# A change to a kernel

A Trainium2 kernel in Tile. Each change is traced through the code before it is run; then its result is given, and at the end why.

## The inputs

From the reference program:

~~~python
D_MODEL = 1024
BATCH = 1
SEQ = 256
DEPTH = 2
HEAD_DIM = 64
NORM_EPS = 1e-6
GMLP_GROUPS = 8
GMLP_WIDTH = GMLP_GROUPS * HEAD_DIM
GMLP_CHUNK = 128
FOX_HEADS = 8
FOX_WIDTH = FOX_HEADS * HEAD_DIM
FOX_Q_BLOCK = 128
MOBA_HEADS = 8
MOBA_WIDTH = MOBA_HEADS * HEAD_DIM
MOBA_BLOCK = 256
MOBA_TOPK = 3
MOBA_Q_CHUNK = 16
ROPE_THETA = 500000.0
ROPE_DIM = HEAD_DIM // 4
SSM_HEADS = 12
SSM_HEAD_DIM = 64
SSM_WIDTH = SSM_HEADS * SSM_HEAD_DIM
SSM_GROUPS = 2
SSM_STATE = 128
SSM_CONV = 4
SSM_CHUNK = 128
SSM_CONV_DIM = SSM_WIDTH + 2 * SSM_GROUPS * SSM_STATE
N_BRANCH = 4
D_FF = 4 * D_MODEL
IN_SPLITS = (2 * GMLP_WIDTH, 3 * FOX_WIDTH, FOX_HEADS, 3 * MOBA_WIDTH,
             SSM_WIDTH, SSM_CONV_DIM, SSM_HEADS, N_BRANCH * D_MODEL)
IN_COLS = sum(IN_SPLITS)
kernel_name = 'conditioned_hybrid_gmlp_fox_moba_ssd_trunk'
~~~

The reference program's inputs, by name, type and shape:

~~~text
x: float32 [1, 256, 1024]
c: float32 [1, 1024]
ada_w: float32 [2, 1024, 6144]
ada_b: float32 [2, 6144]
norm_mix_w: float32 [2, 1024]
w_in: float32 [2, 1024, 10260]
gmlp_ln_w: float32 [2, 512]
gmlp_ln_b: float32 [2, 512]
gmlp_ws: float32 [2, 8, 128, 128]
gmlp_bs: float32 [2, 8, 128]
fox_f_bias: float32 [2, 8]
ssm_conv_w: float32 [2, 4, 1280]
ssm_conv_b: float32 [2, 1280]
ssm_dt_bias: float32 [2, 12]
ssm_a_log: float32 [2, 12]
ssm_d: float32 [2, 12]
ssm_norm_w: float32 [2, 768]
w_branch_a: float32 [2, 512, 1024]
w_branch_b: float32 [2, 512, 1024]
w_branch_c: float32 [2, 512, 1024]
w_branch_d: float32 [2, 768, 1024]
w_out: float32 [2, 1024, 1024]
norm_mlp_w: float32 [2, 1024]
mlp_w1: float32 [2, 1024, 4096]
mlp_w2: float32 [2, 4096, 1024]
final_norm_w: float32 [1024]
~~~

## The kernel

This version passes the check below. Parts that the changes do not touch are left out, as marked.

~~~python
from contextlib import ExitStack
import concourse.bass as bass
import concourse.tile as tile
from concourse import mybir
from concourse._compat import with_exitstack
F32 = mybir.dt.float32
F32R = mybir.dt.float32r
BF16 = mybir.dt.bfloat16
AF = mybir.ActivationFunctionType
ALU = mybir.AluOpType
AX = mybir.AxisListType
PSUM = bass.MemoryType.PSUM
P = 128
D = 1024
L = 2
NT = 2
KT = 8
EPS = 1e-6
C_U, C_V = 0, 512
C_FQ, C_FK, C_FV, C_FF = 1024, 1536, 2048, 2560
C_MQ, C_MK, C_MV = 2568, 3080, 3592
C_Z, C_DT, C_G = 4104, 6152, 6164
# ... lines 23 to 30 stand in the diff
def trunk_kernel(ctx: ExitStack, tc: tile.TileContext, a: dict, out: bass.AP):
    nc = tc.nc
    v, s, g, te = nc.vector, nc.scalar, nc.gpsimd, nc.tensor
    def pool(name, bufs, space=None):
        kw = {"space": space} if space is not None else {}
        return ctx.enter_context(tc.tile_pool(name=name, bufs=bufs, **kw))
    cp = pool("const", 1)
    rp = pool("ring", 6)
    ap_ = pool("act", 1)
    mp = pool("mix", 1)
    sp = pool("small", 2)
    pg = pool("pg", 4, PSUM)
    px = pool("px", 2, PSUM)
    pt = pool("pt", 2, PSUM)
    def w2(shape, nm, dt=F32, tag="w2"):
        return mp.tile(shape, dt, tag=tag, bufs=4 if tag == "w2" else 2, name=nm)
    def tok(nm):
        return mp.tile([P, 512], F32, tag="tok", bufs=7, name=nm)
    def gps(nm):
        return pg.tile([P, 512], F32, tag="gemm", name=nm)
    def xps(nm):
        return px.tile([P, 512], F32, tag="mx", name=nm)
    def tps(nm):
        return pt.tile([P, 4, P], F32, tag="tp", name=nm)
# ... lines 55 to 60 left out
    mka, mkb = cst[:80, K_MA:K_MA + 1], cst[:80, K_MB:K_MB + 1]
    ind = cst[:80, K_IND:K_IND + 20]
# ... lines 63 to 68 left out
    ones = cp.tile([P, P], F32, name="ones")
# ... lines 70 to 83 left out
    ccol = sp.tile([P, KT], F32, tag="ccol", bufs=1, name="ccol")
    v.tensor_copy(ccol, cps[:, 0, :KT])
    cth = sp.tile([P, KT], F32, tag="cth", bufs=1, name="cth")
    s.activation(cth, ccol, AF.Tanh, scale=0.5)
    csil = cp.tile([P, KT], F32, name="csil")
# ... lines 89 to 146 stand in the diff
        units.append(("w", key, w[:, kt0:kt0 + 2, c0:c0 + 512]))
    def plan_chunk(key, src, c0, nk):
        for k in range(0, nk, 2):
            plan_w(key, src, c0, k)
    def ada_list(l, pairs):
        r = []
        for pair in pairs:
            for k in range(KT):
                for j in pair:
                    r.append(("ada", (l, j, k), a["ada_w"][l, k * P:(k + 1) * P, j * D:(j + 1) * D]))
        return r
    branches = {"a": (0, 4), "d": (3, 6), "b": (1, 4), "c": (2, 4)}
    pend = ada_list(0, ((2,), (3, 4), (5,))) + ada_list(1, ((0, 1), (2,), (3, 4), (5,)))
    for l in range(L):
# ... lines 161 to 172 stand in the diff
        for n in range(1, 4):
            plan_chunk((l, f"z{n}"), wi, C_Z + 512 * n, KT)
        def plan_branch(br):
# ... lines 176 to 181 stand in the diff
        plan_branch("a")
        plan_branch("d")
        for nm, c0 in (("mq", C_MQ), ("mk", C_MK), ("mv", C_MV)):
            plan_chunk((l, nm), wi, c0, KT)
        plan_branch("b")
        plan_branch("c")
        for n in range(2):
            plan_chunk((l, f"o{n}"), a["w_out"][l], 512 * n, KT)
        for b in range(8 + 1):
            if b < 8:
                plan_chunk((l, f"w1{b}"), a["mlp_w1"][l], 512 * b, KT)
            if b > 0:
# ... lines 194 to 207 stand in the diff
    ready, acc = {}, {}
    def ada_step(l, j, k, raw):
        if k == 0:
            acc[l, j] = ap_.tile([P, D], F32, tag="acc", bufs=2, name=f"acc{l}{j}")
            v.tensor_scalar(acc[l, j], raw, csil[:, 0:1], None, op0=ALU.mult)
# ... lines 213 to 226 stand in the diff
                te.matmul(ps, ones, acc[l, j][:, 512 * n:512 * n + 512], start=True, stop=True)
                s.copy(gr[:, 512 * n:512 * n + 512], ps)
            mods[l, j] = gr
            return
        ps = tps(f"ssp{l}{j}").rearrange("p a c -> p (a c)")
        for i in range(4):
            te.matmul(ps[32 * i:32 * i + 32, :], ones[:, 0:32],
                      acc[l, j - 1 + i // 2][:, 512 * (i % 2):512 * (i % 2) + 512], start=True, stop=True)
        rs = w2([P, 512], f"ssr{l}{j}")
        s.copy(rs, ps)
        yield 1
        tp = tps(f"sst{l}{j}")
        for i in range(4):
            te.transpose(tp[:, i, :], rs[:, i * P:(i + 1) * P], ident)
        col = params[l]["col"]
        r0 = R_SS1 if j == 1 else R_SS2
        rn = R_NMIX if j == 1 else R_NMLP
        ab = ap_.tile([P, 16], F32, tag=f"ab{j}", bufs=2, name=f"ab{l}{j}")
        v.tensor_tensor(ab.rearrange("p (q f) -> p q f", q=4),
                        tp.rearrange("p f (q r) -> p q f r", q=4)[:, :, :, 0],
# ... lines 247 to 252 stand in the diff
        st["f"] += 1
        if kind == "ada0":
# ... lines 255 to 260 stand in the diff
            for q in range(4):
                if k + q == 0:
                    v.tensor_scalar(ac, raw[:, q, :], csil[:, 0:1], None, op0=ALU.mult)
                else:
                    v.scalar_tensor_tensor(ac, raw[:, q, :], csil[:, k + q:k + q + 1], ac, op0=ALU.mult, op1=ALU.add)
            return
        raw = rp.tile([P, 1024], F32, tag="raw", bufs=3, name=f"raw{i}")
        if kind == "ada":
            nc.sync.dma_start(raw, src)
# ... lines 270 to 278 stand in the diff
        got = []
        while len(got) < n:
            i = st["c"]
            if units[i][0] == "w":
                assert units[i][1] == key, (units[i][1], key)
                got.append(i)
            st["c"] += 1
        while st["f"] < got[-1] + 1:
# ... lines 287 to 297 stand in the diff
            item[1] = next(item[0])
        except StopIteration:
            running.remove(item)
    def pump():
        for item in list(running):
            item[1] -= 1
            if item[1] < 0 and item in running:
                step(item)
    def drain(gen=None):
        for item in list(running):
            if gen is None or item[0] is gen:
                while item in running:
                    step(item)
    def unit_mms(i, t, ps, xhi, xlo, kt0, first, last):
        hi, lo = ready[i]
        for j in range(2):
            k = kt0 + j
            te.matmul(ps, xhi[:, k, :], hi[:, j * 512:j * 512 + 512], start=first and j == 0, stop=False)
            te.matmul(ps, xhi[:, k, :], lo[:, j * 512:j * 512 + 512], start=False, stop=False)
            te.matmul(ps, xlo[:, k, :], hi[:, j * 512:j * 512 + 512], start=False, stop=last and j == 1)
    def gemm(key, nk, xs, ps=None, start=True, stop=True, tfirst=None, alloc=gps):
        n = nk // 2
        if ps is None:
            ps = [alloc(f"ps_{key[0]}{key[1]}_{t}") for t in range(NT)]
        if tfirst is not None:
            got = take(key, n)
            for t in range(NT):
                for u, i in enumerate(got):
                    unit_mms(i, t, ps[t], xs[t][0], xs[t][1], 2 * u, start and u == 0, stop and u == n - 1)
                    if t == NT - 1:
                        ahead(i)
                    if u == n - 1:
                        tfirst(t, ps)
                    pump()
        else:
            for u in range(n):
                i = take(key, 1)[0]
                ahead(i)
                for t in range(NT):
                    unit_mms(i, t, ps[t], xs[t][0], xs[t][1], 2 * u, start and u == 0, stop and u == n - 1)
                pump()
        return ps
    def rstd(src, scale, n, nm):
        r = sp.tile([P, n], F32, tag="rstd", bufs=4, name=nm)
        g.tensor_scalar(r, src, scale, EPS, op0=ALU.mult, op1=ALU.add)
# ... lines 343 to 345 left out
        xn = mp.tile([P, D], F32, tag="mg", bufs=2, name=f"xn{nm}{t}")
# ... lines 347 to 355 left out
    def norm_T(t, ab, hi, lo, nm, full=None, wait=2):
# ... lines 357 to 359 left out
        yield wait
# ... lines 361 to 376 left out
    def xT_tiles(nm):
        r = []
        for t in range(NT):
            r.append((ap_.tile([P, KT, P], F32R, tag=f"xh{t}", name=f"xh{nm}{t}"),
                      ap_.tile([P, KT, P], F32R, tag=f"xl{t}", name=f"xl{nm}{t}")))
        return r
    def yT_tiles(nm, n, tag):
        return [[mp.tile([P, n, P], F32R, tag=tag, bufs=4, name=f"y{w}{nm}{t}") for w in "hl"] for t in range(NT)]
# ... lines 385 to 387 left out
    def transposes(tk, nm, n=4):
        ps = tps(nm)
# ... lines 390 to 392 left out
    def attention(nm, ys, qT, kT, vt, bias):
        groups = [(0, 0), (1, 0), (1, 1)]
        pn = {}
        def scores(t, b):
            nkb = t + 1
            hpb = 4 // nkb
            w = nkb * P
            for e in range(2):
                h0 = 2 * hpb * b + e
# ... lines 402 to 408 stand in the diff
                    te.matmul(sc[:, i, :], qT[r0:r0 + 64, pr_, t * P:(t + 1) * P], kT[r0:r0 + 64, pr_, 0:w],
                              start=bias is None, stop=False)
                    te.matmul(sc[:, i, w - P:w], identb, maskq, start=False, stop=bias is None or i == hpb - 1)
                nmx = sp.tile([P, 4], F32, tag="nmax", bufs=4, name=f"nm{nn}")
                v.tensor_reduce(nmx[:, 0:hpb], sc, axis=AX.X, op=ALU.max, negate=True)
# ... lines 414 to 421 left out
                pn[t, b, e] = p_
        def decays(t, b):
            nkb = t + 1
            hpb = 4 // nkb
# ... lines 426 to 437 stand in the diff
            yield 1
        for gi, (t, b) in enumerate(groups):
            nkb = t + 1
            hpb = 4 // nkb
# ... lines 442 to 467 left out
    def qk_post(l, nm, part, ps, tT, rot):
        tks = []
        for t in range(NT):
            tk = tok(f"{nm}{part}{l}{t}")
            s.activation(tk, ps[t], AF.Copy, scale=0.125 if part == "q" else 1.0)
            if rot:
                k4 = tk.rearrange("p (h c) -> p h c", h=NH)[:, :, 0:16].rearrange("p h (a f) -> p h a f", a=2)
                ra = w2([P, NH, 2, 8], f"ra{part}{l}{t}")
                rb = w2([P, NH, 2, 8], f"rb{part}{l}{t}")
                cs = rope[:, t, 0, None, :].to_broadcast([P, NH, 16]).rearrange("p h (a f) -> p h a f", a=2)
                sn = rope[:, t, 1, None, :].to_broadcast([P, NH, 16]).rearrange("p h (a f) -> p h a f", a=2)
                v.tensor_tensor(ra, k4, cs, op=ALU.mult)
                v.tensor_tensor(rb, k4[:, :, ::-1, :], sn, op=ALU.mult)
                v.tensor_tensor(k4, ra, rb, op=ALU.add)
            tks.append(tk)
        yield 1
        for t in range(NT):
            tp = transposes(tks[t], f"{nm}{part}t{l}{t}")
            if t == 0:
                v.tensor_copy(tT[:, :, t * P:(t + 1) * P], tp)
            else:
                s.copy(tT[:, :, t * P:(t + 1) * P], tp)
            yield 0
    def qkv(l, nm, hT, rot):
        tr = []
# ... lines 493 to 499 stand in the diff
        for t in range(NT):
            vt.append(tok(f"{nm}v{l}{t}"))
            s.copy(vt[t], ps[t])
        return tr[0], tr[1], vt
    def gmlp(l, ps, ya, marks):
        pr = params[l]
        us, vn = [], []
        for which, lst in ((0, us), (1, vn)):
            for t in range(NT):
                tk = tok(f"{'uv'[which]}{l}{t}")
# ... lines 510 to 512 left out
        for t in range(NT):
            tk = vn[t]
            bs = sp.tile([P, 6], F32, tag="bst", name=f"bst{l}{t}")
            v.bn_stats(bs, tk)
            mv = sp.tile([P, 2], F32, tag="bmv", name=f"bmv{l}{t}")
# ... lines 518 to 525 stand in the diff
            for f in range(4):
                for e in range(2):
                    gi = 2 * f + e
# ... lines 529 to 535 stand in the diff
            yield 1
    def zx_post(l, n, ps, zs, xb):
        tks = []
        for t in range(NT):
            tk = tok(f"zx{l}{n}{t}")
            s.copy(tk, ps[t])
            tks.append(tk)
        yield 1
        for t in range(NT):
            tp = transposes(tks[t], f"zxT{l}{n}{t}")
            for lo_, hi_ in ((0, 2), (2, 4)):
                f0 = 4 * n + lo_
                if f0 < 6:
                    s.copy(zs[:, f0:f0 + 2, t * P:(t + 1) * P], tp[:, lo_:hi_, :])
# ... lines 550 to 559 stand in the diff
            te.matmul(ps[32 * j:32 * j + 32, 0:256], pr["w20"][:, k, :], full[:, k, :], start=k < 4, stop=k >= 4)
        sm = w2([P, 256], f"narr{l}")
        v.tensor_copy(sm, ps[:, 0:256])
        yield 0
        p2 = xps(f"nar2{l}")[:, 0:40].rearrange("p (t c) -> p t c", t=2)
        for t in range(NT):
            te.matmul(p2[:, t, :], sm[:, t * P:(t + 1) * P], sel, start=True, stop=True)
        u = sp.tile([P, 2, 20], F32, tag="n0", bufs=1, name=f"n0{l}")
# ... lines 568 to 576 stand in the diff
                f = f0 + i
                s.activation(cw[:, i, :], xb[:, f, 3:259], AF.Identity,
                             scale=col[:, R_CW + 30 + f:R_CW + 31 + f], bias=col[:, R_CB + f:R_CB + f + 1])
                for j in (2, 1, 0):
                    r = R_CW + 10 * j + f
                    v.scalar_tensor_tensor(cw[:, i, :], xb[:, f, j:j + 256], col[:, r:r + 1], cw[:, i, :],
                                           op0=ALU.mult, op1=ALU.add)
            silu = s.activation(cv[:, f0:f0 + 2, :], cw, AF.Silu)
# ... lines 585 to 593 stand in the diff
        v.tensor_tensor(z, z, e, op=ALU.mult)
        z2 = n
        v.tensor_tensor(z2, z, z, op=ALU.mult)
        q = e
        v.tensor_scalar(q, z2, 1.0 / 17.0, None, op0=ALU.mult)
# ... lines 599 to 627 left out
        for t in range(NT):
            xd = mp.tile([P, SH, 64], F32, tag="xdt", bufs=2, name=f"xdt{l}{t}")
            for h in range(2):
# ... lines 631 to 635 left out
                v.tensor_tensor(xd[:, 8 * h:8 * h + 2 * w, :],
                                tp[:, 0:w, :].rearrange("p f (e c) -> p (f e) c", e=2),
                                dt[:, t, 8 * h:8 * h + 2 * w, None].to_broadcast([P, 2 * w, 64]), op=ALU.mult)
                if h == 1 and t == 0:
# ... lines 640 to 654 stand in the diff
            for t in range(NT):
                te.matmul(cbp[:, gi, t, :], cv[:, 6 + gi, t * P:(t + 1) * P], cv[:, 8 + gi, t * P:(t + 1) * P],
                          start=True, stop=True)
        cb = mp.tile([P, 2, 2, P], F32, tag="cb", bufs=1, name=f"cbs{l}")
# ... lines 659 to 666 left out
        for gi in range(2):
            ps = xps(f"st{l}{gi}")
            te.matmul(ps[:, 0:384], bt[:, gi * P:(gi + 1) * P], xde[gi].rearrange("p h c -> p (h c)"),
                      start=True, stop=True)
            s.copy(state[:, 384 * gi:384 * gi + 384], ps[:, 0:384])
        ssp = sp.tile([P, 6, 2], F32, tag="ssp", bufs=1, name=f"ssp{l}")
# ... lines 673 to 681 stand in the diff
            if i < 6:
                f = i
                gi = f // 3
                rr = rrs[f]
# ... lines 686 to 692 stand in the diff
                    v.tensor_tensor(m[:, t], m[:, t], cb[:, gi, t, None, :].to_broadcast([P, 2, P]), op=ALU.mult)
                ep = xps(f"ea{l}{f}")[:, 0:256].rearrange("p (h c) -> p h c", h=2)
                te.matmul(ep, onesa, rr[:, 1], start=True, stop=True)
                ce = w2([P, 2, P], f"ce{l}{f}", F32, "pT")
                s.activation(ce, ep, AF.Exp)
# ... lines 698 to 715 left out
                v.scalar_tensor_tensor(yd, yd, pr["dcol"][:, f:f + 1],
                                       yp[:, 0:2, :].rearrange("p t c -> p (t c)"), op0=ALU.mult, op1=ALU.add)
# ... lines 718 to 744 left out
    def residual(ps, t, n, gr):
        tm = w2([P, 512], f"rs{gr.name}{t}{n}")
        xs_ = x[t][:, n * 512:n * 512 + 512]
        v.tensor_tensor(tm, gr[:, n * 512:n * 512 + 512], ps, op=ALU.mult)
        v.tensor_tensor(xs_, xs_, tm, op=ALU.add)
    def hidden_post(l, b, pw, hb):
        qs = []
        for t in range(NT):
            q = w2([P, 512], f"rl{l}{b}{t}")
            s.activation(q, pw[t], AF.Relu)
            s.activation(q, q, AF.Square)
            qs.append(q)
        yield 1
        for t in range(NT):
# ... lines 759 to 765 stand in the diff
        xn, r = norm_sum(t, "a0")
        v.tensor_scalar(xn, x[t], r, None, op0=ALU.mult)
        for q in range(2):
            tp = transposes(xn[:, 512 * q:512 * q + 512], f"nt0{t}{q}")
            s.copy(fullp[:, 4 * q:4 * q + 4, t * P:(t + 1) * P], tp)
    ab = ap_.tile([P, 16], F32, tag="ab1", bufs=2, name="ab01")
    def first_h(f):
        col = params[0]["col"]
# ... lines 774 to 789 stand in the diff
    def put(dst, ps_pair):
        dst.append(ps_pair)
    next_h = None
    for l in range(L):
        pr = params[l]
        marks, res = {}, {}
        if l == 0:
# ... lines 797 to 880 stand in the diff
            s.activation(mT[t][0][:, 4 * q:4 * q + 4, :], tp, AF.Copy, scale=0.5)
            v.scalar_tensor_tensor(mT[t][1][:, 4 * q:4 * q + 4, :], tp, 0.5,
                                   mT[t][0][:, 4 * q:4 * q + 4, :].bitcast(F32), op0=ALU.mult, op1=ALU.subtract)
        def merge_gen(t, q):
# ... lines 885 to 900 stand in the diff
            if b < 8:
                if b == 0:
                    pw = gemm((l, "w10"), KT, h2, tfirst=lambda t, ps: None, alloc=xps)
                    drain()
                else:
                    pw = gemm((l, f"w1{b}"), KT, h2, alloc=xps)
# ... lines 907 to 915 stand in the diff
                    for n in range(2):
                        gemm((l, f"w2{p}{n}"), 4, hid[p], ps=[yps[0][n], yps[1][n]], start=p == 0, stop=False)
                else:
                    drain(gen_h)
                    got = take((l, f"w2{p}0"), 2) + take((l, f"w2{p}1"), 2)
                    if l + 1 < L:
                        nh = xT_tiles(f"h{l + 1}")
                        nf = mp.tile([P, KT, 2 * P], F32, tag="s10", bufs=1, name=f"full{l + 1}")
                        next_h = (nh, nf)
                    for t in range(NT):
                        for n in range(2):
                            for u in range(2):
                                unit_mms(got[2 * n + u], t, yps[t][n], hid[p][t][0], hid[p][t][1], 2 * u,
                                         False, u == 1)
                                if t == NT - 1:
                                    ahead(got[2 * n + u])
                                pump()
                            residual(yps[t][n], t, n, mods[l, 5])
# ... lines 934 to 940 stand in the diff
            c = slice(n * 512, n * 512 + 512)
            v.scalar_tensor_tensor(xn[:, c], x[t][:, c], r, fw[:, c], op0=ALU.mult, op1=ALU.mult)
            nc.sync.dma_start(out[0, t * P:(t + 1) * P, c], xn[:, c])
# ... lines 944 to 967 left out
def kernel(**inputs):
# ... lines 969 to 974 left out
    arrays, aps = {}, {}
    given = {n: _np.ascontiguousarray(inputs[n]) for n in _INS}
    given["cst"] = _constants()
    for name, arr in given.items():
        arrays[f"in_{name}_dram"] = arr
        aps[name] = nc.dram_tensor(f"in_{name}_dram", arr.shape, _mybir.dt.from_np(arr.dtype),
# ... lines 981 to 986 stand in the diff
~~~

## The check

Each version is built for the chip and then run in the instruction-level simulator with its race detector on. The run must end, and the outputs must be finite and agree with the reference within bounds. A version can fail by a data race, a semaphore race, a deadlock, NaN or inf, wrong values, a read of memory that it has not written, or a refusal by the build. The simulator fills memory that was never written with NaN and refuses most reads of bytes that still belong to an earlier tile. Tile gives a tile its slot at its first write; tiles of one tag take their slots in the order in which the code first writes them, while other ready work may be reordered; a deadlock over slots is found when the kernel is built.

## Change 1, to the kernel above

~~~diff
--- before.py
+++ after.py
@@ -23,8 +23,8 @@
 NH = 8
 SH = 12
 LOOKAHEAD = 2
-R_NMIX, R_NMLP, R_CW, R_CB, R_SS1, R_SS2, R_SNW = 0, 8, 16, 56, 66, 82, 98
-N_ROWS = 104
+(R_NMIX, R_NMLP, R_CW, R_CB, R_SS1, R_SS2, R_SNW, R_LNW, R_LNB) = 0, 8, 16, 56, 66, 82, 98, 104, 108
+N_ROWS = 112
 K_ID, K_U, K_MQ, K_ML, K_ROPE, K_SEL, K_MA, K_MB, K_IND = 0, 128, 256, 384, 512, 576, 596, 597, 598
 N_CST = 618
 @with_exitstack
@@ -89,58 +89,65 @@
     v.scalar_tensor_tensor(csil, cth, 1.0, ccol, op0=ALU.add, op1=ALU.mult)
     v.tensor_scalar(csil, csil, 0.5, None, op0=ALU.mult)
     params, mods = {}, {}
-    def load_cols(l):
+    def load_cols(l, q):
         rows = sp.tile([N_ROWS, P], F32, tag="rows", bufs=1, name=f"rows{l}")
         def row(r, n, src):
-            g.dma_start(rows[r:r + n, :], src.rearrange("(n p) -> n p", p=P))
+            q.dma_start(rows[r:r + n, :], src.rearrange("(n p) -> n p", p=P))
         row(R_SS1, 16, a["ada_b"][l, 0:2048])
         row(R_NMIX, 8, a["norm_mix_w"][l])
         row(R_NMLP, 8, a["norm_mlp_w"][l])
-        g.dma_start(rows[R_CW:R_CW + 40, :], a["ssm_conv_w"][l].rearrange("j (n p) -> (j n) p", p=P))
+        q.dma_start(rows[R_CW:R_CW + 40, :], a["ssm_conv_w"][l].rearrange("j (n p) -> (j n) p", p=P))
         row(R_CB, 10, a["ssm_conv_b"][l])
         row(R_SS2, 16, a["ada_b"][l, 3072:5120])
         row(R_SNW, 6, a["ssm_norm_w"][l])
+        row(R_LNW, 4, a["gmlp_ln_w"][l])
+        row(R_LNB, 4, a["gmlp_ln_b"][l])
         ps = tps(f"colp{l}")
         te.transpose(ps[:, 0, :N_ROWS], rows, ident[:N_ROWS, :N_ROWS])
         col = ap_.tile([P, N_ROWS], F32, tag="col", bufs=2, name=f"col{l}")
         v.tensor_copy(col, ps[:, 0, :N_ROWS])
         params[l] = {"col": col}
-    def load_rows(l):
+    def load_rows(l, q):
         b20 = ap_.tile([P, 20], F32, tag="b20", bufs=2, name=f"b20_{l}")
-        g.dma_start(b20[:, 0:8], a["fox_f_bias"][l].partition_broadcast(P))
-        g.dma_start(b20[:, 8:20], a["ssm_dt_bias"][l].partition_broadcast(P))
+        q.dma_start(b20[:, 0:8], a["fox_f_bias"][l].partition_broadcast(P))
+        q.dma_start(b20[:, 8:20], a["ssm_dt_bias"][l].partition_broadcast(P))
         alog = ap_.tile([P, SH], F32, tag="alog", bufs=2, name=f"alog{l}")
-        g.dma_start(alog, a["ssm_a_log"][l].partition_broadcast(P))
+        q.dma_start(alog, a["ssm_a_log"][l].partition_broadcast(P))
         dcol = ap_.tile([P, 6], F32, tag="dcol", bufs=2, name=f"dcol{l}")
         dsrc = a["ssm_d"][l].rearrange("(n two) -> two n", two=2)
         w20 = ap_.tile([P, KT, 32], F32, tag="w20", bufs=1, name=f"w20_{l}")
         g.memset(w20, 0.0)
         wsrc = a["w_in"][l].rearrange("(k p) c -> p k c", p=P)
-        g.dma_start(w20[:, :, 0:8], wsrc[:, :, C_FF:C_FF + 8])
-        g.dma_start(w20[:, :, 8:20], wsrc[:, :, C_DT:C_DT + 12])
+        q.dma_start(w20[:, :, 0:8], wsrc[:, :, C_FF:C_FF + 8])
+        q.dma_start(w20[:, :, 8:20], wsrc[:, :, C_DT:C_DT + 12])
         for h in range(2):
-            g.dma_start(dcol[h * 64:(h + 1) * 64, :], dsrc[h].partition_broadcast(64))
+            q.dma_start(dcol[h * 64:(h + 1) * 64, :], dsrc[h].partition_broadcast(64))
         bsb = ap_.tile([P, 4, P], F32, tag="bsb", bufs=1, name=f"bsb{l}")
         bsrc = a["gmlp_bs"][l].rearrange("(n two) t -> two n t", two=2)
         for h in range(2):
-            g.dma_start(bsb[h * 64:(h + 1) * 64, :, :], bsrc[h].partition_broadcast(64))
-        lnw = ap_.tile([P, 512], F32, tag="lnw", bufs=1, name=f"lnw{l}")
-        g.dma_start(lnw, a["gmlp_ln_w"][l].partition_broadcast(P))
-        lnb = ap_.tile([P, 512], F32, tag="lnb", bufs=1, name=f"lnb{l}")
-        g.dma_start(lnb, a["gmlp_ln_b"][l].partition_broadcast(P))
+            q.dma_start(bsb[h * 64:(h + 1) * 64, :, :], bsrc[h].partition_broadcast(64))
         wsm = mp.tile([P, 8, P], F32, tag="qk", bufs=2, name=f"wsm{l}")
-        g.dma_start(wsm, a["gmlp_ws"][l].rearrange("g t s -> t g s"))
+        q.dma_start(wsm, a["gmlp_ws"][l].rearrange("g t s -> t g s"))
         g.affine_select(wsm, wsm, pattern=[[0, 8], [-1, P]], compare_op=ALU.is_ge, fill=0.0, base=0,
                         channel_multiplier=1)
-        params[l].update(b20=b20, alog=alog, dcol=dcol, w20=w20, bsb=bsb, lnw=lnw, lnb=lnb, wsm=wsm)
+        params[l].update(b20=b20, alog=alog, dcol=dcol, w20=w20, bsb=bsb, wsm=wsm)
     def spatial_T(l):
         wst = ap_.tile([P, 8, P], F32, tag="wst", bufs=1, name=f"wst{l}")
+        params[l]["wst"] = wst
         for q in range(2):
             ps = tps(f"wst{l}{q}")
             for j in range(4):
                 te.transpose(ps[:, j, :], params[l]["wsm"][:, 4 * q + j, :], ident)
             s.copy(wst[:, 4 * q:4 * q + 4, :], ps)
-        params[l]["wst"] = wst
+            yield 0
+        col, bsb = params[l]["col"], params[l]["bsb"]
+        ps = tps(f"wsum{l}")
+        for f in range(4):
+            for e in range(2):
+                te.matmul(ps[e * 64:(e + 1) * 64, f, :], ones[:, 0:64], wst[:, 2 * f + e, :], start=True, stop=True)
+        for f in range(4):
+            v.scalar_tensor_tensor(bsb[:, f, :], ps[:, f, :], col[:, R_LNB + f:R_LNB + f + 1], bsb[:, f, :],
+                                   op0=ALU.mult, op1=ALU.add)
     units = []
     def plan_w(key, src, c0, kt0):
         w = src.rearrange("(k p) c -> p k c", p=P)
@@ -161,12 +168,15 @@
         wi = a["w_in"][l]
         if l == 0:
             aw = a["ada_w"][0].rearrange("(k p) c -> p k c", p=P)
-            for f in range(4):
-                for j in (1, 0):
-                    for k in range(0, KT, 4):
+            for f in range(5):
+                for nm, c0 in (("u", C_U), ("v", C_V)):
+                    if f > 0:
+                        plan_w((l, nm), wi, c0, 2 * (f - 1))
+                for j, k in ((1, 0), (1, 4), (0, 0), (0, 4)):
+                    if f < 4:
                         units.append(("ada0", (f, j, k), aw[:, k:k + 4, j * D + 256 * f:j * D + 256 * f + 256]))
-                for nm, c0 in (("u", C_U), ("v", C_V), ("z0", C_Z)):
-                    plan_w((l, nm), wi, c0, 2 * f)
+                if f > 0:
+                    plan_w((l, "z0"), wi, C_Z, 2 * (f - 1))
         else:
             for nm, c0 in (("u", C_U), ("v", C_V), ("z0", C_Z)):
                 plan_chunk((l, nm), wi, c0, KT)
@@ -176,6 +186,7 @@
             gi, nk = branches[br]
             for n in range(2):
                 plan_chunk((l, f"g{br}{n}"), wi, C_G + gi * D + 512 * n, KT)
+            for n in range(2):
                 plan_chunk((l, f"p{br}{n}"), a["w_branch_" + br][l], 512 * n, nk)
         for nm, c0 in (("fq", C_FQ), ("fk", C_FK), ("fv", C_FV)):
             plan_chunk((l, nm), wi, c0, KT)
@@ -194,14 +205,23 @@
                 for n in range(2):
                     for k in range(0, 4, 2):
                         plan_w((l, f"w2{b - 1}{n}"), a["mlp_w2"][l], 512 * n, 4 * (b - 1) + k)
-    spread, pi, nw = [], 0, 0
+    spread, pi, credit = [], 0, 0.0
+    l0 = lambda u: u[1][0] == 0
     for u in units:
         spread.append(u)
-        if u[0] == "w":
-            nw += 1
-            if nw > 24 and nw % (2 if pi < 32 else 3) == 0 and pi < len(pend):
-                spread.append(pend[pi])
-                pi += 1
+        if u[0] != "w":
+            continue
+        nm = u[1][1]
+        if nm in ("z1", "z2", "z3") or nm[0] == "m" or nm[:2] in ("gb", "pb", "gc"):
+            credit += 0.5 if l0(u) else 0.2
+        elif nm[:2] in ("ga", "pa") and l0(u):
+            credit += 0.25
+        elif nm[0] == "w" and nm != "w10" and nm[:3] != "w27":
+            credit += 0.75
+        if credit >= 1.0 and pi < len(pend):
+            spread.append(pend[pi])
+            pi += 1
+            credit -= 1.0
     assert pi == len(pend)
     units = spread
     st = {"f": 0, "c": 0}
@@ -213,14 +233,14 @@
         else:
             v.scalar_tensor_tensor(acc[l, j], raw, csil[:, k:k + 1], acc[l, j], op0=ALU.mult, op1=ALU.add)
         if k == KT - 1 and j in (1, 2, 4, 5):
-            start(ada_end(l, j), 3)
+            start(ada_end(l, j))
     def ada_end(l, j):
         if j in (2, 5):
             for n in range(2):
                 gb = w2([1, 512], f"gb{l}{j}{n}")
-                g.dma_start(gb, a["ada_b"][l, None, j * D + 512 * n:j * D + 512 * n + 512])
+                nc.sync.dma_start(gb, a["ada_b"][l, None, j * D + 512 * n:j * D + 512 * n + 512])
                 v.tensor_add(acc[l, j][0:1, 512 * n:512 * n + 512], acc[l, j][0:1, 512 * n:512 * n + 512], gb)
-            yield 2
+            yield 0
             gr = ap_.tile([P, D], F32, tag="gr", bufs=2, name=f"gr{l}{j}")
             for n in range(2):
                 ps = tps(f"grp{l}{j}{n}").rearrange("p a c -> p (a c)")
@@ -247,6 +267,10 @@
                         col[:, r0:r0 + 16].rearrange("p (q f) -> p q f", q=4), op=ALU.add)
         v.scalar_tensor_tensor(ab[:, 8:16], ab[:, 8:16], 1.0, col[:, rn:rn + 8], op0=ALU.add, op1=ALU.mult)
         mods[l, j] = ab
+    lent = {(l, "w10"): {0: "qk", 1: "s10", 2: "s6"} for l in range(L)}
+    lent.update({(l, "u"): {0: "qk", 1: "s6"} for l in range(1, L)})
+    def unit_no(i):
+        return sum(1 for u in units[max(0, i - 12):i] if u[1] == units[i][1])
     def fetch_one():
         i = st["f"]
         kind, key, src = units[i]
@@ -255,6 +279,9 @@
             f, j, k = key
             raw = ap_.tile([P, 4, 256], F32, tag="gr" if k else "acc", bufs=2, name=f"raw{i}")
             nc.sync.dma_start(raw, src)
+            if j == 0 and k == 4:
+                acc[f, j, 4] = raw
+                return
             if k == 0:
                 acc[f, j, 0] = w2([P, 256], f"ac0{f}{j}")
             ac = acc[f, j, 0]
@@ -270,9 +297,16 @@
             ada_step(*key, raw)
             return
         nc.sync.dma_start(raw.rearrange("p (k c) -> p k c", k=2), src)
-        hi = rp.tile([P, 1024], F32R, tag="hi", bufs=4, name=f"hi{i}")
+        where = lent.get(key, {}).get(unit_no(i))
+        if where is None:
+            hi = rp.tile([P, 1024], F32R, tag="hi", bufs=4, name=f"hi{i}")
+            lo = rp.tile([P, 1024], F32R, tag="lo", bufs=4, name=f"lo{i}")
+        elif where == "qk":
+            hi, lo = [mp.tile([P, 1024], F32R, tag="qk", bufs=2, name=f"{w}{i}") for w in ("hi", "lo")]
+        else:
+            two = mp.tile([P, 2, 1024], F32R, tag=where, bufs=1, name=f"hl{i}")
+            hi, lo = two[:, 0, :], two[:, 1, :]
         s.copy(hi, raw)
-        lo = rp.tile([P, 1024], F32R, tag="lo", bufs=4, name=f"lo{i}")
         v.tensor_sub(lo, raw, hi.bitcast(F32))
         ready[i] = (hi, lo)
     def take(key, n):
@@ -287,11 +321,16 @@
             fetch_one()
         return got
     def ahead(i):
-        while st["f"] < min(i + 1 + LOOKAHEAD, len(units)):
+        n = LOOKAHEAD
+        while st["f"] < min(i + 1 + n, len(units)):
+            if units[st["f"]][1] in lent:
+                n = LOOKAHEAD + 3
             fetch_one()
     running = []
     def start(gen, wait=0):
         running.append([gen, wait])
+        if wait < 0:
+            step(running[-1])
         return gen
     def step(item):
         try:
@@ -402,7 +441,7 @@
                 nn = f"{nm}{t}{b}{e}"
                 sc = xps(f"sc{nn}").rearrange("p (h k) -> p h k", h=hpb)
                 if bias is not None:
-                    te.matmul(sc, bias[0][t], pn["rf", t, b, e], start=True, stop=False)
+                    te.matmul(sc, bias[0][:, t * P:(t + 1) * P], pn["rf", t, b, e], start=True, stop=False)
                 r0 = e * 64
                 for i in range(hpb):
                     pr_ = hpb * b + i
@@ -426,12 +465,9 @@
             _, vb, ind = bias
             for e in range(2):
                 h0 = 2 * hpb * b + e
-                hs = slice(h0, h0 + 2 * hpb - 1, 2)
                 rf = w2([80, hpb, nkb * P], f"rf{nm}{t}{b}{e}", F32R, "rr")
-                for kb in range(nkb):
-                    v.tensor_tensor(rf[:, :, kb * P:(kb + 1) * P],
-                                    vb[kb].bitcast(F32)[:, None, :].to_broadcast([80, hpb, P]),
-                                    ind[:, hs, None].to_broadcast([80, hpb, P]), op=ALU.mult)
+                for i, h in enumerate(range(h0, h0 + 2 * hpb, 2)):
+                    s.activation(rf[:, i, :], vb[:, 0:nkb * P].bitcast(F32), AF.Copy, scale=ind[:, h:h + 1])
                 pn["rf", t, b, e] = rf
         if bias is not None:
             decays(0, 0)
@@ -493,7 +529,7 @@
         for part in ("q", "k"):
             ps = gemm((l, nm + part), KT, hT)
             tT = mp.tile([P, 4, 2 * P], F32, tag="qk", bufs=2, name=f"{nm}{part}T{l}")
-            start(qk_post(l, nm, part, ps, tT, rot))
+            start(qk_post(l, nm, part, ps, tT, rot), -1)
             tr.append(tT)
         ps = gemm((l, nm + "v"), KT, hT)
         vt = []
@@ -518,8 +554,6 @@
             v.bn_aggr(mv, bs)
             r = rstd(mv[:, 1:2], 1.0, 1, f"lnr{l}{t}")
             v.tensor_scalar(tk, tk, mv[:, 0:1], r, op0=ALU.subtract, op1=ALU.mult)
-            v.tensor_tensor(tk, tk, pr["lnw"], op=ALU.mult)
-            v.tensor_tensor(tk, tk, pr["lnb"], op=ALU.add)
             yield 1
         for t in range(NT):
             mps = xps(f"mix{l}{t}").rearrange("p (f c) -> p f c", f=4)
@@ -529,7 +563,9 @@
                     te.matmul(mps[e * 64:(e + 1) * 64, f, :], vn[t][:, gi * 64:(gi + 1) * 64], pr["wst"][:, gi, :],
                               start=True, stop=True)
             tm = w2([P, 4, P], f"gm{l}{t}")
-            v.tensor_tensor(tm, mps, pr["bsb"], op=ALU.add)
+            for f in range(4):
+                v.scalar_tensor_tensor(tm[:, f, :], mps[:, f, :], pr["col"][:, R_LNW + f:R_LNW + f + 1],
+                                       pr["bsb"][:, f, :], op0=ALU.mult, op1=ALU.add)
             uT = transposes(us[t], f"uT{l}{t}")
             v.tensor_tensor(tm, tm, uT, op=ALU.mult)
             hilo(ya[t][0], ya[t][1], tm)
@@ -550,10 +586,8 @@
                 else:
                     s.copy(xb[:, f0 - 6:f0 - 4, 3 + t * P:3 + (t + 1) * P], tp[:, lo_:hi_, :])
             yield 0
-    def mamba(l, zs, xb, full, ys, res, marks):
+    def narrow(l, full, res):
         pr = params[l]
-        col = pr["col"]
-        cv = xb[:, :, 3:259]
         ps = xps(f"nar{l}")
         for k in range(KT):
             j = k % 4
@@ -568,9 +602,13 @@
         v.tensor_tensor(u, p2, pr["b20"][:, None, :].to_broadcast([P, 2, 20]), op=ALU.add)
         n = sp.tile([P, 2, 20], F32, tag="n1", bufs=1, name=f"n1{l}")
         v.scalar_tensor_tensor(n, u, -1.0, u, op0=ALU.mult, op1=ALU.min)
-        yield 0
-        with tc.issue_after(marks["gelu"].ins):
-            s.activation(zs, zs, AF.Silu)
+        res["u"], res["n"] = u, n
+    def mamba(l, zs, xb, ys, res, marks):
+        pr = params[l]
+        col = pr["col"]
+        cv = xb[:, :, 3:259]
+        u, n = res["u"], res["n"]
+        s.activation(zs, zs, AF.Silu)
         for f0 in (6, 8, 0, 2, 4):
             cw = w2([P, 2, 256], f"cw{l}{f0}")
             for i in range(2):
@@ -585,9 +623,8 @@
             yield 1
         e = sp.tile([P, 2, 20], F32, tag="n2", bufs=1, name=f"n2{l}")
         ea = sp.tile([P, SH], F32, tag="ea", bufs=1, name=f"ea{l}")
-        with tc.issue_after(silu.ins):
-            s.activation(e, n, AF.Exp)
-            s.activation(ea, pr["alog"], AF.Exp)
+        s.activation(e, n, AF.Exp)
+        s.activation(ea, pr["alog"], AF.Exp)
         z = sp.tile([P, 2, 20], F32, tag="n3", bufs=1, name=f"n3{l}")
         v.tensor_scalar(z, e, 2.0, None, op0=ALU.add)
         v.reciprocal(z, z)
@@ -640,15 +677,14 @@
                     s.copy(bt, tp[:, 2:4, :].rearrange("p f c -> p (f c)"))
             xdt.append(xd)
             yield 1
-        va, vb = [], []
+        va = ap_.tile([80, 2 * P], F32R, tag="va", bufs=1, name=f"va{l}")
+        vb = ap_.tile([80, 2 * P], F32R, tag="vb", bufs=1, name=f"vb{l}")
         ps = tps(f"cT{l}")
         for t in range(NT):
             te.transpose(ps[:80, t, :], c4[:, t].rearrange("p a c -> p (a c)"), ident)
-            va.append(ap_.tile([80, P], F32R, tag=f"va{t}", bufs=1, name=f"va{l}{t}"))
-            vb.append(ap_.tile([80, P], F32R, tag=f"vb{t}", bufs=1, name=f"vb{l}{t}"))
-        for t in range(NT):
-            v.tensor_scalar(va[t], ps[:80, t, :], mka, mkb, op0=ALU.mult, op1=ALU.add)
-            v.tensor_scalar(vb[t], ps[:80, t, :], mkb, mka, op0=ALU.mult, op1=ALU.add)
+        cT = ps[:80, 0:2, :].rearrange("p t c -> p (t c)")
+        v.tensor_scalar(va, cT, mka, mkb, op0=ALU.mult, op1=ALU.add)
+        v.tensor_scalar(vb, cT, mkb, mka, op0=ALU.mult, op1=ALU.add)
         res["va"], res["vb"] = va, vb
         cbp = xps(f"cb{l}").rearrange("p (g t c) -> p g t c", g=2, t=2)
         for gi in range(2):
@@ -673,9 +709,9 @@
         rrs, ms, sqs = {}, {}, {}
         def make_rr(f):
             rrs[f] = w2([80, 2, 2, P], f"rr{l}{f}", F32R, "rr")
-            for t in range(NT):
-                v.tensor_tensor(rrs[f][:, t], va[t].bitcast(F32)[:, None, :].to_broadcast([80, 2, P]),
-                                ind[:, 8 + 2 * f:10 + 2 * f, None].to_broadcast([80, 2, P]), op=ALU.mult)
+            for e_ in range(2):
+                s.activation(rrs[f][:, :, e_, :], va.bitcast(F32).rearrange("p (t c) -> p t c", t=2), AF.Copy,
+                             scale=ind[:, 8 + 2 * f + e_:9 + 2 * f + e_])
         make_rr(0)
         yield 1
         for i in range(8):
@@ -686,7 +722,7 @@
                 lp = xps(f"lt{l}{f}").rearrange("p (t h c) -> p t h c", t=2, h=2)
                 te.matmul(lp, identb, maskl, start=True, stop=False)
                 for t in range(NT):
-                    te.matmul(lp[:, t], vb[t], rr[:, t], start=False, stop=t == 1)
+                    te.matmul(lp[:, t], vb[:, t * P:(t + 1) * P], rr[:, t], start=False, stop=t == 1)
                 m = w2([P, 2, 2, P], f"mt{l}{f}", F32, "pm")
                 s.activation(m, lp, AF.Exp)
                 for t in range(NT):
@@ -759,7 +795,7 @@
             tp = transposes(qs[t], f"hd{l}{b}{t}")
             hilo(hb[t][0], hb[t][1], tp)
             yield 0
-    load_cols(0)
+    load_cols(0, s)
     fullp = mp.tile([P, KT, 2 * P], F32, tag="s10", bufs=1, name="full0")
     hT = xT_tiles("h0")
     for t in range(NT):
@@ -774,16 +810,19 @@
         ps = tps(f"sh0{f}")
         for j in (1, 0):
             for i in range(2):
-                te.matmul(ps[:, 0, 2 * j + i:2 * j + i + 1], acc[f, j, 0][:, i * P:(i + 1) * P], ones[:, 0:1],
-                          start=True, stop=True)
+                dst = ps[:, 0, 2 * j + i:2 * j + i + 1]
+                te.matmul(dst, acc[f, j, 0][:, i * P:(i + 1) * P], ones[:, 0:1], start=True, stop=j == 1)
+                if j == 0:
+                    for q in range(4):
+                        te.matmul(dst, acc[f, j, 4][:, q, i * P:(i + 1) * P], csil[:, 4 + q:5 + q], start=False,
+                                  stop=q == 3)
         v.tensor_tensor(ab.rearrange("p (j k) -> p j k", j=2)[:, :, 2 * f:2 * f + 2],
                         ps[:, 0, 0:4].rearrange("p (j k) -> p j k", j=2),
                         col[:, R_SS1:R_SS1 + 16].rearrange("p (j k) -> p j k", j=2)[:, :, 2 * f:2 * f + 2], op=ALU.add)
         v.scalar_tensor_tensor(ab[:, 8 + 2 * f:10 + 2 * f], ab[:, 8 + 2 * f:10 + 2 * f], 1.0,
                                col[:, R_NMIX + 2 * f:R_NMIX + 2 * f + 2], op0=ALU.add, op1=ALU.mult)
         for k in (2 * f, 2 * f + 1):
-            v.tensor_scalar(fullp[:, k, :], fullp[:, k, :], ab[:, 8 + k:9 + k], ab[:, k:k + 1],
-                            op0=ALU.mult, op1=ALU.add)
+            s.activation(fullp[:, k, :], fullp[:, k, :], AF.Identity, scale=ab[:, 8 + k:9 + k], bias=ab[:, k:k + 1])
         for t in range(NT):
             hilo(hT[t][0][:, 2 * f:2 * f + 2, :], hT[t][1][:, 2 * f:2 * f + 2, :],
                  fullp[:, 2 * f:2 * f + 2, t * P:(t + 1) * P])
@@ -797,84 +836,86 @@
             full = fullp
             firsts = {"u": [gps(f"ps_0u_{t}") for t in range(NT)], "v": [gps(f"ps_0v_{t}") for t in range(NT)],
                       "z0": [xps(f"ps_0z0_{t}") for t in range(NT)]}
-            for f in range(4):
-                while units[st["f"]][0] == "ada0":
-                    fetch_one()
-                first_h(f)
-                for nm in ("u", "v", "z0"):
-                    i = take((0, nm), 1)[0]
+            for f in range(5):
+                for nm in ("u", "v"):
+                    if f > 0:
+                        i = take((0, nm), 1)[0]
+                        ahead(i)
+                        for t in range(NT):
+                            unit_mms(i, t, firsts[nm][t], hT[t][0], hT[t][1], 2 * f - 2, f == 1, f == 4)
+                if f < 4:
+                    while st["f"] < len(units) and (units[st["f"]][0] == "ada0" or (f, 0, 4) not in
+                                                    [(q[0], q[1], q[2]) for q in acc if len(q) == 3]):
+                        fetch_one()
+                    first_h(f)
+                if f > 0:
+                    i = take((0, "z0"), 1)[0]
                     ahead(i)
                     for t in range(NT):
-                        unit_mms(i, t, firsts[nm][t], hT[t][0], hT[t][1], 2 * f, f == 0, f == 3)
+                        unit_mms(i, t, firsts["z0"][t], hT[t][0], hT[t][1], 2 * f - 2, f == 1, f == 4)
                 if f == 0:
-                    load_rows(0)
+                    load_rows(0, s)
             pu, pv, pz = firsts["u"], firsts["v"], firsts["z0"]
-            spatial_T(0)
+            start(spatial_T(0))
         else:
             hT, full = next_h
             pu = gemm((l, "u"), KT, hT, tfirst=lambda t, ps: None)
             pv = gemm((l, "v"), KT, hT)
             pz = None
         ya = yT_tiles(f"a{l}", 4, "y2")
-        start(gmlp(l, (pu, pv), ya, marks))
+        start(gmlp(l, (pu, pv), ya, marks), -1)
         zs = mp.tile([P, 6, 2 * P], F32, tag="s6", bufs=1, name=f"zs{l}")
         xb = mp.tile([P, 10, 2 * P + 3], F32, tag="s10", bufs=1, name=f"xb{l}")
         yd = yT_tiles(f"d{l}", 6, "y3")
         if pz is not None:
-            start(zx_post(l, 0, pz, zs, xb))
-        gen_d = mamba(l, zs, xb, full, yd, res, marks)
+            start(zx_post(l, 0, pz, zs, xb), -1)
+        start(narrow(l, full, res))
         for n in range(1 if l == 0 else 0, 4):
             ps = gemm((l, f"z{n}"), KT, hT)
-            start(zx_post(l, n, ps, zs, xb))
-            if n == 0 or (l == 0 and n == 1):
-                pump()
-                next(gen_d)
-                next(gen_d)
-                g.memset(xb[:, :, 0:3], 0.0)
+            start(zx_post(l, n, ps, zs, xb), -1)
+        g.memset(xb[:, :, 0:3], 0.0)
+        gen_d = mamba(l, zs, xb, yd, res, marks)
         start(gen_d, 3)
         qT, kT, vt = qkv(l, "f", hT, False)
         mg = [mp.tile([P, D], F32, tag="mg", bufs=2, name=f"mg{l}{t}") for t in range(NT)]
+        def gates(br, n):
+            pgt = gemm((l, f"g{br}{n}"), KT, hT)
+            th = []
+            for t in range(NT):
+                h = tok(f"th{l}{br}{n}{t}")
+                s.activation(h, pgt[t], AF.Tanh, scale=0.5)
+                th.append(h)
+            return th
+        def add(br, n, t, th, pp):
+            dst = mg[t][:, n * 512:n * 512 + 512]
+            if br == "a":
+                v.scalar_tensor_tensor(dst, th[t], 1.0, pp[t], op0=ALU.add, op1=ALU.mult)
+            else:
+                v.scalar_tensor_tensor(th[t], th[t], 1.0, pp[t], op0=ALU.add, op1=ALU.mult)
+                v.tensor_tensor(dst, dst, th[t], op=ALU.add)
         def branch(br, ys, before=None, last=None):
-            nk = branches[br][1]
+            ths = [gates(br, n) for n in range(2)]
+            if before is not None:
+                before()
             for n in range(2):
-                pgt = gemm((l, f"g{br}{n}"), KT, hT)
-                th = []
+                pp = gemm((l, f"p{br}{n}"), branches[br][1], ys)
                 for t in range(NT):
-                    h = tok(f"th{l}{br}{n}{t}")
-                    s.activation(h, pgt[t], AF.Tanh, scale=0.5)
-                    th.append(h)
-                if n == 0 and before is not None:
-                    before()
-                def add(t, pp):
-                    dst = mg[t][:, n * 512:n * 512 + 512]
-                    if br == "a":
-                        v.scalar_tensor_tensor(dst, th[t], 1.0, pp[t], op0=ALU.add, op1=ALU.mult)
-                    else:
-                        v.scalar_tensor_tensor(th[t], th[t], 1.0, pp[t], op0=ALU.add, op1=ALU.mult)
-                        v.tensor_tensor(dst, dst, th[t], op=ALU.add)
+                    add(br, n, t, ths[n], pp)
                     if last is not None:
                         last(t, n)
-                if last is not None and n == 1:
-                    gemm((l, f"p{br}{n}"), nk, ys, tfirst=add)
-                else:
-                    pp = gemm((l, f"p{br}{n}"), nk, ys)
-                    for t in range(NT):
-                        add(t, pp)
         branch("a", ya)
         if l + 1 < L:
-            load_cols(l + 1)
-        branch("d", yd, before=lambda: drain(gen_d)) if False else None
-        drain(gen_d)
+            load_cols(l + 1, nc.sync)
         yb = yT_tiles(f"b{l}", 4, "y2")
-        gen_b = start(attention(f"f{l}", yb, qT, kT, vt, (res["va"], res["vb"], ind)))
-        branch("d", yd)
-        drain(gen_b)
-        qT, kT, vt = qkv(l, "m", hT, True)
-        drain()
+        gen_b, gen_c = [], []
+        def before_d():
+            drain(gen_d)
+            gen_b.append(start(attention(f"f{l}", yb, qT, kT, vt, (res["va"], res["vb"], ind))))
+        branch("d", yd, before=before_d)
+        qTm, kTm, vtm = qkv(l, "m", hT, True)
         yc = yT_tiles(f"c{l}", 4, "y3")
-        gen_c = start(attention(f"m{l}", yc, qT, kT, vt, None))
-        branch("b", yb)
-        drain(gen_c)
+        gen_c.append(start(attention(f"m{l}", yc, qTm, kTm, vtm, None), 2))
+        branch("b", yb, before=lambda: drain(gen_b[0]))
         mT = xT_tiles(f"m{l}")
         def merge_T(t, q):
             tp = transposes(mg[t][:, q * 512:q * 512 + 512], f"mT{l}{t}{q}")
@@ -885,16 +926,17 @@
             merge_T(t, q)
             return
             yield
-        branch("c", yc, last=lambda t, n: start(merge_gen(t, n), 0 if t == 0 else 1))
+        branch("c", yc, before=lambda: drain(gen_c[0]),
+               last=lambda t, n: start(merge_gen(t, n), 0 if t == 0 else 1))
+        po = gemm((l, "o0"), KT, mT)
         drain()
-        po = gemm((l, "o0"), KT, mT, tfirst=lambda t, ps: residual(ps[t], t, 0, mods[l, 2]))
+        for t in range(NT):
+            residual(po[t], t, 0, mods[l, 2])
         h2 = xT_tiles(f"h2{l}")
         def after_o(t, ps):
             residual(ps[t], t, 1, mods[l, 2])
             start(norm_T(t, mods[l, 4], h2[t][0], h2[t][1], f"b{l}"))
         gemm((l, "o1"), KT, mT, tfirst=after_o)
-        if l + 1 < L:
-            load_rows(l + 1)
         yps = [[gps(f"yps{l}{t}{n}") for n in range(2)] for t in range(NT)]
         hid = {}
         for b in range(9):
@@ -907,9 +949,11 @@
                 tag = "y2" if b % 2 else "y3"
                 hid[b] = [[mp.tile([P, 4, P], F32R, tag=tag, bufs=4, name=f"h{w}{l}{b}{t}") for w in "hl"]
                           for t in range(NT)]
-                gen_h = start(hidden_post(l, b, pw, hid[b]))
+                gen_h = start(hidden_post(l, b, pw, hid[b]), -1)
+            if b == 1 and l + 1 < L:
+                load_rows(l + 1, nc.sync)
             if b == 4 and l + 1 < L:
-                spatial_T(l + 1)
+                start(spatial_T(l + 1))
             if b > 0:
                 p = b - 1
                 if p < 7:
@@ -934,7 +978,7 @@
                         if l + 1 < L:
                             start(norm_T(t, mods[l + 1, 1], nh[t][0], nh[t][1], f"a{l + 1}", nf))
     fw = mp.tile([P, D], F32, tag="qk", bufs=2, name="fw")
-    g.dma_start(fw, a["final_norm_w"].partition_broadcast(P))
+    nc.sync.dma_start(fw, a["final_norm_w"].partition_broadcast(P))
     for t in range(NT):
         xn, r = norm_sum(t, "z")
         for n in range(2):
@@ -981,6 +1025,7 @@
                                    kind="ExternalInput").ap()
     out = nc.dram_tensor("out_0_dram", (1, NT * P, D), _mybir.dt.float32, kind="ExternalOutput").ap()
     with _tile.TileContext(nc) as tc:
-        trunk_kernel(tc, aps, out)
+        with tc.manual_schedule():
+            trunk_kernel(tc, aps, out)
     r = _run(nc, [arrays], core_ids=[0])
     return r.results[0]["out_0_dram"]
~~~

### Trace

1. Hunks in order.
   - `N_ROWS` goes from 104 to 112, with new row bases `R_LNW`=104 and `R_LNB`=108.
   - `load_cols` and `load_rows` take a queue `q`; tiles `lnw` and `lnb` go.
   - `spatial_T` becomes a generator and folds the layernorm bias into `bsb`.
   - Layer 0 units are reordered, branch units are reordered, and ada units are placed by `credit`.
   - `ada_end` waits less. `lent` puts some weight units in tags qk, s10 and s6. The `j == 0, k == 4` raw tile stays live.
   - `ahead` looks further and `start` accepts -1.
   - `va`/`vb` become single tiles; `rf` and `rr` move to ScalarE activations. `narrow` is split from `mamba`.
   - `branch` makes both gates first; attention generators overlap more; `manual_schedule` wraps the kernel.

2. Rows. The two new sources have 512 elements, so 4 rows of 128: 104..107 and 108..111. The transpose is `ident[:112, :112]` into `ps[:, 0, :112]`, inside 128. Space: `lnw` and `lnb` free 4096 bytes; s6 grows from 6*256*4=6144 to 2*1024*4=8192 bytes; `col` grows by 32 bytes in each of two buffers. The total falls.

3. Is the layernorm folding right? `mps[e*64+c, f, :]` is channel `128f+64e+c`, and `col[p, R_LNW+f]` is weight `128f+p`. These agree. The bias is `lnb[c]` times the sum over s of `wst[s,g,t]`, which `ones[:, 0:64]` against `wst[:, 2 * f + e, :]` gives on the same partitions. Each scalar_tensor_tensor has one PSUM tensor and one SBUF tensor, as VectorE allows.

4. Is `bsb` updated before `gmlp` reads it? `spatial_T(0)` starts with wait 0 and yields 0, so it steps on pumps 1, 2 and 3 of z1. `gmlp` steps at once, then yields 1, so it needs two pumps per step: stats t=1 comes no earlier than pump 2 and the mix no earlier than pump 4. An extra yield in lines 510-512 only delays it. `params[l]["wst"] = wst` is set in the first step. The order holds.

5. `first_h` accumulation. Columns 2 and 3 are single matmuls. For j=0, column 0 gets start, then four matmuls with `csil[:, 4+q]`, then column 1 starts. The PSUM page of the Trainium skill says a starting matmul clears bits over the whole bank, not data. Column 0 is complete by then, so nothing is lost. Raw tiles in tag gr alternate: `(f,1,4)`, then `(f,0,4)`. The next `(f+1,0,4)` needs the slot that `first_h(f)` has already read, because `ahead` crosses into f+1 only from u(f) or v(f). No overlap arises.

6. First-layer loop. f=0 fetches four ada0 units and stops at u0, with `(0,0,4)` present. f=1 takes u0 and v0 with kt0=0, finishes ada0(1), runs `first_h(1)`, then z0 at kt0=0. f=4 uses kt0=6 with stop, and makes no `first_h`. Unit order matches `take`.

7. Does `assert pi == len(pend)` hold? There are 32+48=80 ada units. Layer 0 credit: z 12, m 12 and gb/pb/gc 20 units at 0.5 give 22; ga/pa 12 at 0.25 give 3; MLP 28+28 units at 0.75 give 42; total 67. Layer 1 adds 8.8 and then more than 4 in its MLP. 80 is reached. Deadlines: index 23 (`mods[0,4]`) comes before the end of gc; 48 (`mods[1,1]`) is in layer 0's MLP; 72 is met at 75.8 before o0 of layer 1; 80 comes after a few w1 units. All precede use.

8. acc slots, two buffers. In the MLP, `acc[1,1]` (index 33) needs the slot of `acc[0,5]`, last given at index 31. With A31, u, A32, u, A33, lookahead 2 fetches A33 two pumps after A31. `ada_end` now finishes its two halves in two pumps. At 47 to 48 one pump suffices, since the first half does the reads. The shorter waits fit.

9. Lent tiles. w10 units 0, 1, 2 are fetched at o1's u=2, t=1, after `drain()`; the attention and mamba readers of qk, s10 and s6 are already written. Unit 3 takes the ring slot of o1 unit 0, already consumed. `wsm1` is loaded at b=1, after w10 ran. Layer 1's u takes qk and s6; `zs` of layer 1 is first written after the u GEMM. For w27, u2 and u3 take the ring slots of got[0] and got[1], both done. `unit_no` counts back only 12 units, enough here.

10. s10 at `narrow`: `full` is read at pump 1 of the first z GEMM; `xb` is first written after z1 has ended. `narrow` sets `res["u"]` on pump 2, while `mamba` starts on pump 4 of fq. The last `zx_post` writes at pumps 2 and 3, ahead of it; the memset of `xb[:, :, 0:3]` is also earlier.

11. PSUM under a fixed order. The gemm tag has four slots. `gmlp`, `zx_post`, `qk_post` and `hidden_post` are stepped at once by -1, so their evacuation can precede the next GEMM's first write; where gmlp first yields is in left-out lines. o0 and o1 are closed by residuals before the four `yps`.

12. Is `mT` written before o0 reads it? q=0 generators start after pc0; pc1 has two pumps, serving t=0 then t=1. q=1 starts before o0: t=0 on the pump after u=0, t=1 after u=1. Units u=2 and u=3 read k=4..7 afterwards. This is exactly in time.

13. Overlap of the two attentions. tok has 7 slots; `vt` 2, `vtm` 2 and four `th` would be 8, so the first attention must finish before the last `th`. Pumps: pd 6, moba 12, gb 8, so 26 are available. The new `qT` in tag qk is first written at mk's second pump, number 12; `gen_b`, earlier in `running`, steps on pumps 1, 3, 5, 7, 9 and 11 if it yields 1. Five steps after the decays step allow third-group scores at pump 11 under two yields a group. `gen_c` first steps at pump 21. Lines 442-467, which hold the yields, are left out, so the printed lines show no failure but do not close this.

14. `rf` and `rr`: `scale=ind[:, h:h + 1]` is an [80,1] operand from partition 0; the ScalarE page allows per-partition scale pointers. The range `h0, h0+2, ...` gives hpb heads as the old slice did. `va[:, t*P:...]` matches the old per-t tiles.

15. Queue moves. Plain DMAs, no cast or accumulate, are legal on Scalar and Sync queues; the DMA page ties casts and accumulates to GpSimd. Descriptor counts are small.

16. Weighing. No fault is shown. The riskiest new access is the first write of moba's `qT` into a fox qk slot under a fixed order; a deadlock would be the first failure, and the pump order of `gen_b` ahead of `qk_post` in `running` supports it, short of the unseen yields. The tight counts in steps 8, 9 and 12 all land correctly, so a pass is expected.

Verdict before the run: it passes the check (chance of passing: 77 in 100).

### Result

The version passed the check.

## Why change 1 passed

A near version deadlocked:

~~~text
DeadlockException: Deadlock detected!
Tile ps_0z1_0_606 (needed by I-612, InstMatmult from kernel.py::352) is waiting for a slot of tag 'gemm' of pool 'pg' (bufs=4); all of that tag's slots are held by ps_0u_0_172, ps_0u_1_173, ps_0v_0_174, ps_0v_1_175.
Tile raw34_734 (needed by I-735, InstDMACopy from kernel.py::299) is waiting for a slot of tag 'raw' of pool 'ring' (bufs=3); all of that tag's slots are held by raw31_654, raw32_693, raw33_699.
If the tiles on a line above must be live at the same time, raise bufs= for their tag or give some of them another tag.
  line 1025, in kernel: with _tile.TileContext(nc) as tc:
~~~

From that version to this one:

~~~diff
--- before.py
+++ after.py
@@ -330,4 +330,6 @@
     def start(gen, wait=0):
         running.append([gen, wait])
+        if wait < 0:
+            step(running[-1])
         return gen
     def step(item):
@@ -528,5 +530,5 @@
             ps = gemm((l, nm + part), KT, hT)
             tT = mp.tile([P, 4, 2 * P], F32, tag="qk", bufs=2, name=f"{nm}{part}T{l}")
-            start(qk_post(l, nm, part, ps, tT, rot))
+            start(qk_post(l, nm, part, ps, tT, rot), -1)
             tr.append(tT)
         ps = gemm((l, nm + "v"), KT, hT)
@@ -862,14 +864,14 @@
             pz = None
         ya = yT_tiles(f"a{l}", 4, "y2")
-        start(gmlp(l, (pu, pv), ya, marks))
+        start(gmlp(l, (pu, pv), ya, marks), -1)
         zs = mp.tile([P, 6, 2 * P], F32, tag="s6", bufs=1, name=f"zs{l}")
         xb = mp.tile([P, 10, 2 * P + 3], F32, tag="s10", bufs=1, name=f"xb{l}")
         yd = yT_tiles(f"d{l}", 6, "y3")
         if pz is not None:
-            start(zx_post(l, 0, pz, zs, xb))
+            start(zx_post(l, 0, pz, zs, xb), -1)
         start(narrow(l, full, res))
         for n in range(1 if l == 0 else 0, 4):
             ps = gemm((l, f"z{n}"), KT, hT)
-            start(zx_post(l, n, ps, zs, xb))
+            start(zx_post(l, n, ps, zs, xb), -1)
         g.memset(xb[:, :, 0:3], 0.0)
         gen_d = mamba(l, zs, xb, yd, res, marks)
@@ -948,5 +950,5 @@
                 hid[b] = [[mp.tile([P, 4, P], F32R, tag=tag, bufs=4, name=f"h{w}{l}{b}{t}") for w in "hl"]
                           for t in range(NT)]
-                gen_h = start(hidden_post(l, b, pw, hid[b]))
+                gen_h = start(hidden_post(l, b, pw, hid[b]), -1)
             if b == 1 and l + 1 < L:
                 load_rows(l + 1, nc.sync)
~~~

The easiest place to break is z1's first write in layer 0. Tag `gemm` has `bufs=4`, and `firsts` fills all four slots with u and v (z0 uses `xps`). `gemm` issues `unit_mms` for a unit and only then calls `pump()`. So a generator queued with wait 0 takes its first step after z1's first matmuls.

In the near version `start(gmlp(l, (pu, pv), ya, marks))` did just that. The message shows the result: `ps_0z1_0_606`, needed by the matmul I-612, waits for `gemm` slots held by `ps_0u_0_172`, `ps_0u_1_173`, `ps_0v_0_174` and `ps_0v_1_175`. Their reads in `gmlp` come later in code order. The `raw34_734` line is likely a follow-on: split copies stand behind the stuck matmuls.

Here `if wait < 0: step(running[-1])` with `-1` runs `gmlp` to its first yield before z1, so the u and v reads precede the write. Where that yield stands is left out; the pass indicates it follows those reads.

The earlier passing kernel also had `start(gmlp(...))` without a step. There ready work could likely be reordered; `manual_schedule` is new. The rule comes from the message and code: with code order kept, a slot's last read must be issued before its next tile's first write if that read depends on that write or stands on its engine behind work that does.

The trace in hindsight. Step 11 decided it: it names the four slots and the `-1` step that lets evacuation "precede the next GEMM's first write", which the near run confirms for `gmlp`. Step 16, however, ranked moba's `qT` in the qk tag as the riskiest access, not this one. One count is false, on the safe side: step 8 puts A33 two pumps after A31, but A31 stands two units past the first `w12` unit, so `ahead` fetches it there, and A33 is fetched at the fourth `w12` unit, three pumps later; the conclusion that the waits fit stands. The other recounted numbers hold: credit 67, then 75.8, against 80; pump 12 for `qT`; pump 21 for `gen_c`; three pumps for `spatial_T`. Steps 11 and 13 rested on left-out yields, and step 4 partly on lines 510-512. The result settles, for this build and simulator, that the code order around the two attentions does not deadlock and that the u and v evacuation comes in time; it settles nothing about the chip.

To carry over. When a change fixes code order with `manual_schedule`, check for each full PSUM tag that the generator step reading the old tiles is issued before the first matmul into the new tile, and not first at the `pump()` after it.
